# A change to a kernel

A Trainium2 kernel in raw Bass. Each change is traced through the code before it is run; then its result is given, and at the end why.

## The inputs

From the reference program:

~~~python
D_MODEL = 2048
BATCH = 1
SEQ = 256
DEPTH = 1
DEC_BATCH = 8
DEC_SEQ = 4
PAST_LEN = 2048
PAGE_SIZE = 128
HG_HEADS = 16
HG_KDIM = 128
HG_VDIM = D_MODEL // HG_HEADS
HG_CHUNK = 64
ML_HEADS = 8
ML_VDIM = D_MODEL // ML_HEADS
ML_QKDIM = ML_VDIM // 2
ML_CHUNK = 64
D_FF = ((8 * D_MODEL // 3 + 255) // 256) * 256
CONV_W = 3
EPS = 1e-6
HG_KW = HG_HEADS * HG_KDIM
HG_VW = HG_HEADS * HG_VDIM
ML_QKW = ML_HEADS * ML_QKDIM
ML_VW = ML_HEADS * ML_VDIM
IN_SPLITS = (HG_KW, HG_KW, HG_VW, HG_VW, ML_QKW, ML_QKW, ML_VW, ML_HEADS, ML_HEADS, ML_VW, D_MODEL, D_MODEL)
D_IN = sum(IN_SPLITS)
kernel_name = 'hgrn2_mlstm_convffn_adaln_step'
_drawn_inputs = setup_inputs
def setup_inputs(seed: int = 0) -> dict:
    key = jax.random.key(seed)
    ks = jax.random.split(key, 24)
    nrm = lambda k, shape, s: jax.random.normal(k, shape, jnp.float32) * s
    D = D_MODEL
    return {
        'x_prompt': nrm(ks[0], (BATCH, SEQ, D), 1.0),
        'x_sample': nrm(ks[1], (DEC_BATCH, DEC_SEQ, D), 1.0),
        'c_prompt': nrm(ks[2], (BATCH, D), 1.0),
        'c_sample': nrm(ks[3], (DEC_BATCH, D), 1.0),
        'state_hgrn': nrm(ks[4], (DEPTH, DEC_BATCH, HG_HEADS, HG_KDIM, HG_VDIM), 0.5),
        'state_mlstm_C': nrm(ks[5], (DEPTH, DEC_BATCH, ML_HEADS, ML_QKDIM, ML_VDIM), 0.5),
        'state_mlstm_n': nrm(ks[6], (DEPTH, DEC_BATCH, ML_HEADS, ML_QKDIM), 0.5),
        'state_mlstm_m': nrm(ks[7], (DEPTH, DEC_BATCH, ML_HEADS), 1.0),
        'state_conv': nrm(ks[8], (DEPTH, DEC_BATCH, CONV_W - 1, D_FF), 1.0),
        'ada_w': nrm(ks[9], (DEPTH, D, 6 * D), 0.5 * D ** -0.5),
        'ada_b': nrm(ks[10], (DEPTH, 6 * D), 0.02),
        'w_in': nrm(ks[11], (DEPTH, D, D_IN), D ** -0.5),
        'hg_lb_logits': nrm(ks[12], (DEPTH + 1, HG_KW), 0.1),
        'hg_norm_w': 1.0 + nrm(ks[13], (DEPTH, HG_VW), 0.02),
        'ml_i_bias': nrm(ks[14], (DEPTH, ML_HEADS), 0.1),
        'ml_f_bias': jnp.linspace(3.0, 6.0, ML_HEADS, dtype=jnp.float32)[None, :] + nrm(ks[15], (DEPTH, ML_HEADS), 0.1),
        'ml_norm_w': 1.0 + nrm(ks[16], (DEPTH, ML_VW), 0.02),
        'w_out': nrm(ks[17], (DEPTH, D, D), D ** -0.5),
        'conv_w': nrm(ks[18], (DEPTH, CONV_W, D_FF), CONV_W ** -0.5),
        'conv_b': nrm(ks[19], (DEPTH, D_FF), 0.02),
        'w_up': nrm(ks[20], (DEPTH, D, 2 * D_FF), D ** -0.5),
        'w_down': nrm(ks[21], (DEPTH, D_FF, D), D_FF ** -0.5),
        'final_norm_w': 1.0 + nrm(ks[22], (D,), 0.02),
    }
def setup_inputs(seed=0):
    import zlib
    import numpy as np
    out = dict(_drawn_inputs(seed))
    spreads = {}
    factors = {'hg_norm_w': 8.0, 'ml_norm_w': 8.0, 'conv_b': 8.0, 'final_norm_w': 2.829}
    for name, (base, spread) in spreads.items():
        noise = np.random.default_rng([zlib.crc32(name.encode()), seed]).standard_normal(out[name].shape)
        drawn = base * np.exp(spread * noise) if base else spread * noise
        out[name] = __import__('jax').numpy.asarray(drawn.astype(out[name].dtype))
    for name, factor in factors.items():
        out[name] = (out[name] * factor).astype(out[name].dtype)
    return out
~~~

## The kernel

This version passes the check below. Parts that the changes do not touch are left out, as marked.

~~~python
from contextlib import ExitStack
import numpy as np
import concourse.bass as bass
from concourse import mybir
F32 = mybir.dt.float32
F32R = mybir.dt.float32r
I32 = mybir.dt.int32
ALU = mybir.AluOpType
ACT = mybir.ActivationFunctionType
P = 128
D = 2048
KT = D // P
TP = 256
NS = 8
LS = 4
TS = NS * LS
T = TP + TS
TPAD = 3 * P
NB = 1 + NS
EPS = 1e-6
HH = 16
MH = 8
# ... lines 23 to 37 left out
FREE = 1
LEAD = 3
RING = 4
KC = 4
CN = 256
# ... lines 43 to 48 left out
UP_KINDS = "sssa" * 4 + "ssss"
ARING = 2
# ... lines 51 to 58 left out
N_P1 = ml_base(4)
N_P2 = ahead(N_P1, 1, 24, 4)
N_UP = ahead(N_P2, 1, 8, 4)
def up2_base(i):
    return ahead(N_UP, i, 16, 2)
# ... lines 64 to 69 left out
UNITS = 8
# ... lines 71 to 75 left out
A_HG = 16
A_ML = A_HG + 4 * 3
A_UP = A_ML + 4 * 3
# ... lines 79 to 97 left out
def build(nc, x_prompt, x_sample, c_prompt, c_sample, state_hgrn, state_mlstm_C, state_mlstm_n, state_mlstm_m,
# ... lines 99 to 101 left out
    xT_spill = nc.dram_tensor("xT_spill", (P, KT * T), F32).ap()
    x1_spill = nc.dram_tensor("x1_spill", (P, KT * T), F32).ap()
    with ExitStack() as ctx:
        def sb(name, shape, dt=F32, stack=ctx):
            return stack.enter_context(nc.sbuf_tensor(name, shape, dt))
        def sem(name):
            return ctx.enter_context(nc.semaphore(name))
# ... lines 109 to 115 left out
        xh = sb("xh", [P, KT, T], F32R, stack=split)
        xl = sb("xl", [P, KT, T], F32R, stack=split)
# ... lines 118 to 125 left out
        sel = sb("sel", [P, NB])
        mod = sb("mod", [P, 6 * KT, NB])
        par = sb("par", [P, 4, P])
        cst = sb("cst", [P, FT, NS * 2])
# ... lines 130 to 135 stand in the diff
        setup = ExitStack()
        mixer = ExitStack()
        ffn = ExitStack()
        merged = sb("merged", [P, KT, T], stack=mixer)
# ... lines 140 to 215 left out
        md2 = sb("md2", [P, 3], stack=ml_mem)
        mf = sb("mf", [P, 3], stack=ml_mem)
# ... lines 218 to 226 stand in the diff
        early = ExitStack()
        sb("ff_later", [P, 36, T], stack=early)
        araw_up = sb("araw_up", [P, ARING, KC, CN], stack=early)
# ... lines 230 to 232 left out
        AB = 2 + TP + NS * (2 + LS)
# ... lines 234 to 244 left out
        ps = ctx.enter_context(nc.psum_tensor("ps", [P, 2, 2, 512], F32))
        R = ctx.enter_context(nc.psum_tensor("R", [P, 3, 512], F32))
        ab = ctx.enter_context(nc.psum_tensor("ab", [P, 512], F32))
        Rf = R[:].rearrange("p a b -> p (a b)")
        landed = [sem(f"landed{i}") for i in range(RING)]
        hi_done = sem("hi_done")
        lo_done = sem("lo_done")
        used = sem("used")
        a_landed = [sem(f"a_landed{i}") for i in range(ARING)]
        a_used = sem("a_used")
        u_landed = [sem(f"u_landed{i}") for i in range(URING // 2)]
        u_used = sem("u_used")
        ada_rows = sem("ada_rows")
        ada_cols = sem("ada_cols")
        ada_free = sem("ada_free")
        bank_free = [sem("bank_free0"), sem("bank_free1")]
        ld_c, ld_x, ld_par, ld_conv, ld_gw, ld_gs = (sem(n) for n in ("ld_c", "ld_x", "ld_par", "ld_conv", "ld_gw", "ld_gs"))
        const = sem("const")
        c_silu, small_t, small_c = sem("c_silu"), sem("small_t"), sem("small_c")
# ... lines 264 to 270 stand in the diff
        hg = {n: sem("hg_" + n) for n in ("pad", "zero", "fs", "lf", "b", "bm", "exp", "qk", "fr", "cp", "vc", "ac", "sig", "gate",
                                          "kh", "vt", "sc", "kt", "tok", "pt", "vm", "u", "state", "s0", "o", "us", "ss", "rs",
                                          "scaled", "y", "yt", "snew", "out", "st")}
        ml = {n: sem("ml_" + n) for n in ("pad", "zero", "cp", "vc", "sig", "gate", "lr", "bc", "kT", "qk", "mk", "es", "arg",
                                          "dx", "pm", "qi", "vT", "mv", "vm", "c0", "n0", "num", "dn", "ss", "f", "rs", "cs", "y",
# ... lines 276 to 282 stand in the diff
        x2_m, x2_a, x2_sq, x2_acc = (sem(n) for n in ("x2_m", "x2_a", "x2_sq", "x2_acc"))
        y_w, y_t, y_c = sem("y_w"), sem("y_t"), sem("y_c")
        zab = sem("zab")
        ada_v = ada_w[0].rearrange("(kt p) n -> p kt n", p=P)
        win_v = w_in[0].rearrange("(kt p) n -> p kt n", p=P)
        out_v = w_out[0].rearrange("(kt p) n -> p kt n", p=P)
        up_v = w_up[0].rearrange("(kt p) n -> p kt n", p=P)
        down_v = w_down[0].rearrange("(kt p) n -> p kt n", p=P)
# ... lines 291 to 294 left out
        def mid(a, n):
            return a.rearrange("p (a m) -> p a m", a=1).to_broadcast([a.shape[0], n, a.shape[1]])
        def rep_last(a, n):
            return a.rearrange("p (m a) -> p m a", a=1).to_broadcast([a.shape[0], a.shape[1], n])
        def rep3(a, n):
            return a.rearrange("p k (m a) -> p k m a", a=1).to_broadcast([a.shape[0], a.shape[1], a.shape[2], n])
        def seq(a, n):
            return a.rearrange("p (c t) -> p c t", t=n)
        def seq3(a, n):
            return a.rearrange("p k (c t) -> p k c t", t=n)
# ... lines 305 to 324 left out
        def _(sp):
# ... lines 326 to 395 left out
        def _(pe):
            mm = nc.tensor.matmul
# ... lines 398 to 401 left out
            def drain(steps):
                for _ in steps:
                    pass
            def chunk(c, k, first, last, bank, hi, lo, kt0, steps, half=None):
                pe.wait_ge(lo_done, c)
                s = k % RING
                for kk in range(KC):
                    if half is not None and kk % 2 == 0:
                        pe.wait_ge(xlo, half + kk // 2)
                    for m in range(2):
                        cols = slice(P * m, P * (m + 1))
                        o = ps[:, bank, m, 0:T]
                        mm(o, whi[:, s, kk, cols], hi[:, kt0 + kk, :], start=first and kk == 0, stop=False)
                        mm(o, whi[:, s, kk, cols], lo[:, kt0 + kk, :], start=False, stop=False)
                        x = mm(o, wlo[:, s, kk, cols], hi[:, kt0 + kk, :], start=False, stop=last and kk == KC - 1)
                        if kk == KC - 1 and m == 1:
                            x.then_inc(used, 1)
                    next(steps, None)
# ... lines 420 to 423 left out
            def ada_turn(n, acc):
                pe.wait_ge(ada_rows, UNITS + n - A_HG + 1)
# ... lines 426 to 428 left out
            now = [0]
            def turns(order, step, head, i):
                for k, j, _, o in order:
                    while now[0] < k:
                        yield
                    drain(step(j, o, head + j, i))
                    yield
            def stream(N, kinds, a0=None, steps=None, length=4, kt0=0, xparts=None, halves=None, a_ring=araw):
                steps = nothing() if steps is None else steps
                for k, kind in enumerate(kinds):
                    if kind == "s":
                        q = before(kinds, k, "s")
                        now[0] = q
                        b, s = q // length, q % length
                        if s == 0:
# ... lines 444 to 450 stand in the diff
                            pe.wait_ge(ada_free, UNITS + a0 - A_HG + e // 4 + FREE)
                        pe.wait_ge(a_landed[e % ARING], 16 // ARING * before_a(a0) + 16 * (e // ARING + 1))
                        ada_chunk(a_ring[:, e % ARING], e % 4 == 0, e % 4 == 3, ab, KC * (e % 4)).then_inc(a_used, 1)
                    if k >= 2 and kinds[k - 2] == "a" and before(kinds, k - 1, "a") % 4 == 0:
                        ada_turn(a0 + before(kinds, k - 1, "a") // 4 - 1, ab)
                drain(steps)
            pe.sem_inc(used, FREE)
# ... lines 458 to 492 left out
            for u in range(UNITS):
                def tiles(h, u=u):
                    if u == 0 and h == 0:
                        pe.wait_ge(ld_x, 48)
                    if u < 4:
                        kt = 4 * u + h
# ... lines 499 to 679 left out
            pe.wait_ge(ada_free, UNITS + FREE)
# ... lines 681 to 684 left out
            for g, r in enumerate((8, 13, 14)):
                for t in range(2):
                    tr(R[:, 0, 32 * g + MH * t:32 * g + MH * (t + 1)], merged[0:MH, r, P * t:P * (t + 1)])
                x = tr(R[:, 0, 32 * g + 2 * MH:32 * g + 3 * MH], rowpad[:, P * g:P * (g + 1)])
            x.then_inc(row_t, 1)
            pe.wait_ge(row_c, 3)
            with pe.Fori(0, 3) as i:
                stream(hg_base(i + 1), HG_KINDS, A_HG + 3 + 3 * i, turns(in_order(HG_TURNS, HG_DUE_PE), hg_step, 4 * i, i))
            stream(ml_base(0), ML_KINDS, A_ML, turns(in_order(HG_TURNS_ML, HG_DUE_PE), hg_step, 12, 3))
            pe.wait_ge(hg["out"], HH + FREE)
            with pe.Fori(0, 3) as i:
                stream(ml_base(i + 1), ML_KINDS, A_ML + 3 + 3 * i, turns(in_order(ML_TURNS, ML_DUE_PE), ml_step, 2 * i, i))
# ... lines 697 to 710 stand in the diff
                stream(up1_base(i), "s" * 8)
            def down(i, g0=None):
                for u in range(4):
                    pe.wait_ge(bank_free[u % 2], down_base(i)[1] + u // 2 + FREE)
                    for s in range(11):
# ... lines 716 to 718 left out
                        chunk(down_base(i)[0] + k + 1, k, s == 0, s == 10, u % 2, ffh, ffl, KC * s, nothing())
                        if i == 0 and k % 2 == 0 and k < 22:
                            g = k // 2
                            pe.wait_ge(ab_tail, 44 + FREE)
# ... lines 723 to 747 left out
        def _(act):
            A = nc.scalar.activation
            def hi(N, k, first=False):
                s = k % RING
                act.wait_ge(landed[s], 4 * N[0] + 16 * (k // RING + 1))
                if first and k < RING:
                    act.wait_ge(u_used, 4 * (UNITS - 1) + k // 2 + 1)
                else:
                    act.wait_ge(used, N[0] + k - 3 + FREE)
                A(whi[:, s], raw[:, s], ACT.Copy).then_inc(hi_done, 1)
            def ada_rows_of(acc):
                A(arows0[:, :], acc[:, 0:CN], ACT.Copy).then_inc(ada_rows, 1)
# ... lines 760 to 762 left out
            act.dma_start(xtm[0:TS, 2, :], x_sample.rearrange("b t d -> (b t) d")).then_inc(ld_x, 16)
# ... lines 764 to 768 left out
            A(cs[:, :, 1:NB].rearrange("p k b -> p b k"), ab[:, 0:P].rearrange("p (b k) -> p b k", k=KT), ACT.Copy).then_inc(small_c, 1)
            A(cs[:, :, 0:1].rearrange("p k b -> p (k b)"), ab[:, P:P + KT], ACT.Copy).then_inc(small_c, 1)
# ... lines 771 to 795 stand in the diff
                        act.wait_ge(x_t, kt + 1)
                        A(xT[:, kt, :], R[:, kt % 2, 0:T], ACT.Copy).then_inc(x_c, 1)
                    act.wait_ge(x_c, 4 * (u + 1) + X_FREE)
                    A(merged[:, 4 * u:4 * u + 4, :], xT[:, 4 * u:4 * u + 4, :], ACT.Square).then_inc(sq_done, 1)
# ... lines 800 to 802 left out
                A(urows[:, u % 2, :], ps[:, u % 2, 0, :], ACT.Copy).then_inc(ada_rows, 1)
                if u == 0:
# ... lines 805 to 808 left out
                    A(par[:, 3, 0:108], R[:, 2, 3 * P:3 * P + 108], ACT.Copy).then_inc(small_c, 1)
# ... lines 810 to 816 left out
            for g in range(2):
                act.wait_ge(small_t, g + 3)
                A(cst[:, :, 8 * g:8 * g + 8].rearrange("p f r -> p r f"), R[:, 1 + g, 0:8 * FT].rearrange("p (r f) -> p r f", f=FT), ACT.Copy).then_inc(small_c, 1)
# ... lines 820 to 833 stand in the diff
                if q == 9:
                    act.wait_ge(gmm, 1)
                    act.wait_ge(ld_gs, 48)
                    act.wait_ge(xlo, 4)
                    A(r[:, 0, :], R[0:MH, 0, 0:T], ACT.Identity, bias=gb[:, 0:1]).then_inc(row_a, 1)
                    A(r[:, 1, :], R[32:32 + MH, 0, 0:T], ACT.Identity, bias=gb[:, 1:2]).then_inc(row_a, 1)
# ... lines 840 to 842 left out
                    A(r[:, 3, :], r[:, 2, :], ACT.Exp, scale=-1.0).then_inc(row_a, 1)
                    act.wait_ge(row_a, 4)
                    A(r[:, 4, :], r[:, 3, :], ACT.Ln, bias=onec[0:MH, 0:1]).then_inc(row_a, 1)
# ... lines 846 to 849 left out
            def stream(N, kinds, a0=None, evict=None, hook=None, each=None):
                for k, kind in enumerate(kinds):
                    n = before(kinds, k, kind)
                    if kind == "a":
                        if n % 4 == 3:
                            act.wait_ge(a_used, before_a(a0) + n + 1 + FREE)
                            ada_rows_of(ab)
                        continue
                    hi(N, n + LEAD, N is N_HG)
                    if hook is not None:
                        hook(n)
                    if n % 4 == 3 and evict is not None:
                        act.wait_ge(used, N[0] + n + 1 + FREE)
                        evict(n // 4, n // 4 % 2)
                    if each is not None:
                        each(n)
# ... lines 866 to 1001 left out
            with act.Fori(0, 3) as i:
# ... lines 1003 to 1006 left out
                stream(ml_base(i + 1), ML_KINDS, A_ML + 3 + 3 * i, ml_evict(i), hook)
            act.wait_ge(ml["out"], 6 + FREE)
            act.wait_ge(used, N_P1[0] + FREE)
            for g in range(3):
# ... lines 1011 to 1016 stand in the diff
            for g in range(2):
                act.wait_ge(ml["out"], 7 + g + FREE)
# ... lines 1019 to 1031 stand in the diff
                    i = first + n // 8
                    if n % 8 == 3:
                        act.wait_ge(used, N[0] + n + 1 + FREE)
                        act.wait_ge(ff_conv, 6 * i + FREE)
                        act.wait_ge(ab_tail, 2 * i + FREE)
                        A(abuf[:, :, 2:2 + TP], ps[:, 0, :, 0:TP], ACT.Copy).then_inc(ab_ready, 1)
                        A(seq3(abuf[:, :, 2 + TP:AB], 2 + LS)[:, :, :, 2:2 + LS], seq3(ps[:, 0, :, TP:T], LS), ACT.Copy).then_inc(bank_free[0], 1)
                    if n % 8 == 5:
                        act.wait_ge(ff_conv, 6 * (i + 1) + FREE)
                        A(acv[:, :, 0:AB - 2], acv[:, :, 0:AB - 2], ACT.Gelu).then_inc(ff_gelu, 1)
                    if n % 8 == 7:
                        act.wait_ge(bank_free[1], N_UP[1] + i + 1 + FREE)
                        A(ffh[:, bass.ds(2 * i, 2), :], yb[:, :, :], ACT.Copy).then_inc(ff_hi, 1)
# ... lines 1045 to 1075 left out
        def _(dve):
            TT, TSC, STT = nc.vector.tensor_tensor, nc.vector.tensor_scalar, nc.vector.scalar_tensor_tensor
# ... lines 1078 to 1090 left out
            def stream(N, kinds, a0=None, hook=None, each=None):
                for k, kind in enumerate(kinds):
                    n = before(kinds, k, "s")
                    if kind == "s":
                        lo(N, n + LEAD, N is N_HG)
                        if hook is not None:
                            hook(n)
                    if k >= 2 and kinds[k - 2] == "a" and before(kinds, k - 1, "a") % 4 == 0:
                        ada_block(a0 + before(kinds, k - 1, "a") // 4 - 1, ab, ada_free)
                    if kind == "s" and each is not None:
                        each(n)
# ... lines 1102 to 1113 left out
            def normalise(nth, src, tmp, g):
                TT(tmp[:, 4 * g:4 * g + 4, :], src[:, 4 * g:4 * g + 4, :], mid(rstd[:, :], 4), ALU.mult).then_inc(xn_done, 1)
            def samples(nth, tmp, g, shift, scale):
                a, b = 4 * g, 4 * g + 4
                m = 4 * (nth - 1) + g
                dve.wait_ge(xn_done, m + 1)
                v = seq3(tmp[:, a:b, TP:T], LS)
                TT(v, v, rep3(mod[:, scale + a:scale + b, 1:NB], LS), ALU.mult).then_inc(md_s, 1)
                dve.wait_ge(md_s, 2 * m + 1)
                TT(v, v, rep3(mod[:, shift + a:shift + b, 1:NB], LS), ALU.add).then_inc(md_s, 1)
            def low_parts(nth, tmp, g):
                dve.wait_ge(xhi, (0 if nth == 1 else 9) + g + 1)
                TT(xl[:, 4 * g:4 * g + 4, :], tmp[:, 4 * g:4 * g + 4, :], xh[:, 4 * g:4 * g + 4, :].bitcast(F32), ALU.subtract).then_inc(xlo, 1)
# ... lines 1127 to 1141 left out
            TSC(lbc[:, 0, :], lsum, 1.0, None, ALU.subtract).then_inc(lb_d, 1)
            TSC(lbc[:, 1, :], lsum, -1.0, 1.0, ALU.mult, ALU.add).then_inc(lb_d, 1)
            dve.wait_ge(gw_hi, 1)
            TT(gwl[:, :, :], gw[:, :, :], gwh[:, :, :].bitcast(F32), ALU.subtract).then_inc(gw_lo, 1)
            low_parts(1, merged, 0)
            low_parts(1, merged, 1)
            unit(5)
            dve.wait_ge(ada_free, 6 + FREE)
            samples(1, merged, 2, 0, KT)
            low_parts(1, merged, 2)
            unit(6)
            unit(7)
            dve.wait_ge(ada_free, UNITS + FREE)
            samples(1, merged, 3, 0, KT)
            lo(N_HG, 0, True)
# ... lines 1157 to 1176 stand in the diff
                cnt[0] += 1
                ins.then_inc(row_d, 1)
                dve.wait_ge(row_d, cnt[0])
            def gate_rows(q):
                nM = seq(LR[:, TP:T], LS)
                if q == 9:
                    dve.wait_ge(row_a, 5)
                    dve.wait_ge(const, CONST_ALL)
                    row(TSC(r[:, 5, :], r[:, 1, :], 0.0, None, ALU.min))
# ... lines 1186 to 1226 left out
            def hg_step(j, o, n, i):
                h = n
                if o == "pt":
                    count = known(dve, n + 1)
# ... lines 1231 to 1332 left out
            def parts(a, b, n):
                dve.wait_ge(xhi, n)
                TT(xl[:, a:b, :], merged[:, a:b, :], xh[:, a:b, :].bitcast(F32), ALU.subtract).then_inc(xlo, 1)
            for g in range(3):
                parts(4 * g, 4 * g + 4, 4 + g + 1)
            def gate(u):
                return mod[:, 2 * KT + 2 * u:2 * KT + 2 * u + 2, :]
            def first_part(n):
                if n % 3 == 2:
                    u = n // 3
                    if u == 0:
                        dve.wait_ge(ml["cp"], 2 * 4)
                        dve.wait_ge(ml["vc"], 4)
                        dve.wait_ge(ml["gate"], 4)
                        dve.wait_ge(ada_free, UNITS + 8 + FREE)
                    b, kt = u % 2, slice(2 * u, 2 * u + 2)
                    dve.wait_ge(used, N_P1[0] + n + 1 + FREE)
                    TT(mixo[:, kt, 0:TP], ps[:, b, :, 0:TP], gate(u)[:, :, 0:1].to_broadcast([P, 2, TP]), ALU.mult).then_inc(x1_m, 1)
                    TT(seq3(mixo[:, kt, TP:T], LS), seq3(ps[:, b, :, TP:T], LS), rep3(gate(u)[:, :, 1:NB], LS), ALU.mult).then_inc(bank_free[b], 1)
            def hook(k):
                for j, o in due_at(k, OUT_TURNS, OUT_DUE):
                    ml_step(j, o, 6 + j, 3)
# ... lines 1355 to 1373 stand in the diff
            def up_stream(N, kinds, a0, first):
                def each(n):
                    i = first + n // 8
                    if n % 8 == 4:
                        dve.wait_ge(bank_free[0], N_UP[1] + i + 1 + FREE)
                        dve.wait_ge(ab_lead, i + 1)
                        for m in range(2):
                            c1 = bass.ds(2 * i + m, 1)
                            TSC(acv[:, m, 0:AB - 2], abuf[:, m, 0:AB - 2], cw[0][:, c1], cb[:, c1], ALU.mult, ALU.add).then_inc(ff_conv, 1)
                        for w in (1, 2):
                            for m in range(2):
                                c1 = bass.ds(2 * i + m, 1)
                                dve.wait_ge(ff_conv, 6 * i + 2 * (w - 1) + m + 1 + FREE)
                                STT(acv[:, m, 0:AB - 2], abuf[:, m, w:w + AB - 2], cw[w][:, c1], acv[:, m, 0:AB - 2], ALU.mult, ALU.add).then_inc(ff_conv, 1)
                    if n % 8 == 7:
                        dve.wait_ge(used, N[0] + n + 1 + FREE)
                        dve.wait_ge(ff_gelu, i + 1)
                        dve.wait_ge(ff_lo, i + FREE)
                        TT(yb[:, :, 0:TP], acv[:, :, 0:TP], ps[:, 1, :, 0:TP], ALU.mult).then_inc(ff_y, 1)
                        for m in range(2):
                            x = TT(seq(yb[:, m, TP:T], LS), seq(acv[:, m, 2 + TP:AB], 2 + LS)[:, :, 0:LS], seq(ps[:, 1, m, TP:T], LS), ALU.mult)
                            x.then_inc((ff_y, bank_free[1])[m], 1)
                        dve.wait_ge(ff_hi, i + 1)
                        TT(ffl[:, bass.ds(2 * i, 2), :], yb[:, :, :], ffh[:, bass.ds(2 * i, 2), :].bitcast(F32), ALU.subtract).then_inc(ff_lo, 1)
# ... lines 1398 to 1402 left out
            def down(i):
                for k in range(44):
                    if i == 0 or k + LEAD < 44:
                        lo(down_base(i), k + LEAD)
                    if k % 11 == 10:
                        b = 4 * i + k // 11
                        kt = slice(2 * b, 2 * b + 2)
                        g2 = mod[:, 5 * KT + 2 * b:5 * KT + 2 * b + 2, :]
                        if b == 0:
                            dve.wait_ge(back_1, 16)
                            dve.wait_ge(ada_free, UNITS + 32 + FREE)
                        dve.wait_ge(used, down_base(i)[0] + k + 1 + FREE)
# ... lines 1415 to 1417 left out
                        TT(do[:, :, 0:TP], ps[:, b % 2, :, 0:TP], g2[:, :, 0:1].to_broadcast([P, 2, TP]), ALU.mult).then_inc(x2_m, 1)
                        TT(seq3(do[:, :, TP:T], LS), seq3(ps[:, b % 2, :, TP:T], LS), rep3(g2[:, :, 1:NB], LS), ALU.mult).then_inc(bank_free[b % 2], 1)
                        dve.wait_ge(bank_free[b % 2], N_DOWN[1] + b // 2 + 1 + FREE)
                        TT(x1f[:, kt, :], x1f[:, kt, :], do, ALU.add).then_inc(x2_a, 1)
            down(0)
            down(1)
            dve.wait_ge(rs_done, 6)
            for kt in range(KT):
                STT(yT[:, kt, :], x1f[:, kt, :], par[:, 1, 32 + kt:33 + kt], rstd[:, :], ALU.mult, ALU.mult).then_inc(y_w, 1)
            for e in range(1, 12, 2):
                dve.wait_ge(y_t, e + 1)
                dve.wait_ge(y_c, e)
                w = P if e < 8 else TS
                nc.vector.tensor_copy(ytm[0:w, e // 4, 512 * (e % 4):512 * (e % 4) + 512], R[0:w, e % 3, :]).then_inc(y_c, 1)
# ... lines 1432 to 1438 stand in the diff
                cnt[0] += 1
                ins.then_inc(const, 1)
# ... lines 1441 to 1445 left out
            cst_(nc.gpsimd.memset(ones[:, :], 1.0))
# ... lines 1447 to 1501 left out
            def ready(s, count):
                count = known(pool, count)
# ... lines 1504 to 1531 left out
            def hg_heads(i, n0, front=None):
# ... lines 1533 to 1539 left out
                for j in range(4):
# ... lines 1541 to 1547 left out
                    G(S0[:, :, :], S0[:, :, :], rep_last(AC[:, 3, j, :], P), ALU.mult).then_inc(hg["scaled"], 1)
# ... lines 1549 to 1559 left out
            def ml_gate(i):
                ready(ml["sig"], i + 1)
                G(mWG[:, :, :], mSG[:, 0:4, :], mSG[:, 4:8, :], ALU.mult).then_inc(ml["gate"], 1)
            def ml_load(n):
# ... lines 1564 to 1570 stand in the diff
                for j in range(2):
                    n = n0 + j
                    ready(ml["mv"], 2 * (n + 1))
                    G(mVM[:, :, :], mid(mV[:, 2, 0:MV], 2), rep_last(rmask[:, :], MV), ALU.mult).then_inc(ml["vm"], 1)
                    ready(ml["c0"], 16 * (n + 1))
                    ready(ml["num"], n + 1)
                    G(C0[:, :, :], C0[:, :, :], rep_last(es[:, TS:TS + NS], MV + 1), ALU.mult).then_inc(ml["cs"], 1)
# ... lines 1578 to 1585 stand in the diff
                    pool.dma_start(C_p[0, 0, bass.ds(n, 1)].rearrange("o k v -> (o k) v"), Cp[:, :]).then_inc(ml["st"], 16)
                    if j == 0:
                        ml_load(n + 1)
            n0v = par[:, 3, 44:108].rearrange("p (b h) -> p b h", h=MH)
# ... lines 1590 to 1599 left out
            for a in (dx[:, TPAD:4 * P], mQz[:, :, :]):
                nc.gpsimd.memset(a, 0.0).then_inc(ml["zero"], 1)
            nc.gpsimd.memset(mV[:, :, MV:MV + 1], 1.0).then_inc(ml["zero"], 1)
# ... lines 1603 to 1629 stand in the diff
                count = known(pool, 6 * i + FREE)
                pool.wait_ge(const, CONST_ALL)
                pool.wait_ge(ff_conv, count)
                leads = seq3(abuf[:, :, 2 + TP:AB], 2 + LS)
                pool.wait_ge(ab_tail, 2 * i + FREE)
                for m in range(2):
                    x = nc.gpsimd.tensor_copy(seq(abuf[:, m, 2 + TP:AB], 2 + LS)[:, :, 0:2], cst[:, bass.ds(2 * i + m, 1), :].rearrange("p o (b j) -> p (o b) j", j=2))
                x.then_inc(ab_lead, 1)
                count = known(pool, N_UP[1] + i + 1 + FREE)
                pool.wait_ge(const, CONST_ALL)
                pool.wait_ge(bank_free[0], count)
                nc.gpsimd.tensor_copy(tails[:, bass.ds(2 * i, 2), 0:2], abuf[:, :, TP:TP + 2]).then_inc(ab_tail, 1)
                for m in range(2):
                    x = nc.gpsimd.tensor_copy(tails[:, bass.ds(2 * i + m, 1), 2:].rearrange("p o (b j) -> p (o b) j", j=2), seq(abuf[:, m, 2 + TP:AB], 2 + LS)[:, :, LS:LS + 2])
                x.then_inc(ab_tail, 1)
            pool.wait_ge(used, N_DOWN[0] + FREE)
# ... lines 1646 to 1652 stand in the diff
                        pool.wait_ge(tl_c, g + 1)
                        pool.dma_start(cv_p[0, 0, :, 512 * g:512 * g + 512], cts[0:2, g % 2, :]).then_inc(st_cv[g % 2], 16)
                        pool.dma_start(cv_s[0].rearrange("b j f -> (b j) f")[:, 512 * g:512 * g + 512], cts[2:2 + NS * 2, g % 2, :]).then_inc(st_cv[g % 2], 16)
                pool.wait_ge(x2_sq, b + 1)
                pool.wait_ge(x2_acc, b)
                G(sqf[:, :, :], sqf[:, :, :], sqd[:, :, :], ALU.add).then_inc(x2_acc, 1)
# ... lines 1659 to 1677 left out
~~~

## The check

Each version is built for the chip and then run in the instruction-level simulator with its race detector on. The run must end, and the outputs must be finite and agree with the reference within bounds. A version can fail by a data race, a semaphore race, a deadlock, NaN or inf, wrong values, a read of memory that it has not written, or a refusal by the build. The simulator fills memory that was never written with NaN and refuses most reads of bytes that still belong to an earlier tile. The race detector takes semaphore waits and drains, with what follows from them, as order. Queue order serves between TensorE's matmuls and transposes, except in the row-tile case below; on another engine it does not order a compute instruction's write after an earlier compute instruction's read, whatever the distance. It also counts as data races, when nothing orders them, two engines on one PSUM bank and 32-partition quadrant, reads included; two matmuls from different row tiles of one tiling mode into one bank and quadrant; and two Pool instructions in which different Q7 cores both read or both write the same 16 partitions, the cores being counted from each operand's start partition. A wait on an engine's compute instruction covers its earlier compute instructions. Most reads of SBUF or PSUM bytes last written under another tensor's name are refused, padding included.

## Change 1, to the kernel above

~~~diff
--- before.py
+++ after.py
@@ -130,6 +130,7 @@
         ident = sb("ident", [P, P])
         ones = sb("ones", [P, P])
         epsc = sb("epsc", [P, 1])
+        warm = sb("warm", [P, 1])
         onec = sb("onec", [P, 1])
         rstd = sb("rstd", [P, T])
         lnms = sb("lnms", [P, T])
@@ -218,9 +219,8 @@
         ml_mem.close()
         post = ExitStack()
         mixo = sb("mixo", [P, KT, T], stack=post)
-        xT2 = sb("xT2", [P, KT, T], stack=post)
-        sqacc = sb("sqacc", [P, 4, T], stack=post)
-        x1s = sb("x1s", [P, 2, 2, TS], stack=post)
+        x1q = sb("x1q", [P, KT, T], stack=post)
+        x1s = sb("x1s", [P, KT, TS], stack=post)
         post.close()
         mixer.close()
         ffh = sb("ffh", [P, FT, T], F32R, stack=ffn)
@@ -264,7 +264,7 @@
         x_t, x_c = sem("x_t"), sem("x_c")
         sq_done, ms_done, rs_done, xn_done = (sem(n) for n in ("sq_done", "ms_done", "rs_done", "xn_done"))
         sc_one, md_p, md_s, xhi, xlo = (sem(n) for n in ("sc_one", "md_p", "md_s", "xhi", "xlo"))
-        back_x, spill_1, back_1 = (sem(n) for n in ("back_x", "spill_1", "back_1"))
+        back_x, back_x2, spill_1, back_1 = (sem(n) for n in ("back_x", "back_x2", "spill_1", "back_1"))
         lb_a, lb_d = sem("lb_a"), sem("lb_d")
         gw_hi, gw_lo, gmm, row_a, row_d, row_t, row_c = (sem(n) for n in ("gw_hi", "gw_lo", "gmm", "row_a", "row_d", "row_t", "row_c"))
         st_n, st_y, st_cv = sem("st_n"), sem("st_y"), [sem("st_cv0"), sem("st_cv1")]
@@ -276,7 +276,7 @@
                                           "yt", "stp", "hh", "out", "st1", "c1", "cn", "st2", "c2", "st")}
         row_p = sem("row_p")
         n_t, n_c = sem("n_t"), sem("n_c")
-        x1_m, x1_p, x1_a, x1_sq, x1_acc = (sem(n) for n in ("x1_m", "x1_p", "x1_a", "x1_sq", "x1_acc"))
+        x1_m, x1_pre, x1_c, x1_s, x1_sq = (sem(n) for n in ("x1_m", "x1_pre", "x1_c", "x1_s", "x1_sq"))
         ab_ready, ab_lead, ab_tail = sem("ab_ready"), sem("ab_lead"), sem("ab_tail")
         ff_conv, ff_gelu, ff_y, ff_hi, ff_lo = (sem(n) for n in ("ff_conv", "ff_gelu", "ff_y", "ff_hi", "ff_lo"))
         tl_t, tl_c = sem("tl_t"), sem("tl_c")
@@ -444,7 +444,7 @@
                             pe.wait_ge(bank_free[b % 2], N[1] + b // 2 + FREE)
                         if xparts is not None and b == 0:
                             pe.wait_ge(xlo, xparts + s + 1)
-                        chunk(N[0] + q + 1, q, s == 0, s == length - 1, b % 2, xh, xl, kt0 + KC * s, steps, halves if q == 0 else None)
+                        chunk(N[0] + q + 1, q, s == 0, s == length - 1, b % 2, xh, xl, kt0 + KC * s, steps, None if halves is None or b else halves + 2 * q)
                     else:
                         e = before(kinds, k, "a")
                         if e % 4 == 0:
@@ -697,14 +697,20 @@
             stream(N_P1, "s" * 24, steps=turns(in_order(OUT_TURNS, OUT_DUE_PE), ml_step, 6, 3), length=3, xparts=4)
             pe.wait_ge(ml["c2"], MH + FREE)
             nc.tensor.transpose(R[0:NB * MH, 1, 0:P], nnew[:].rearrange("p a b -> p (a b)"), ident[:, :]).then_inc(n_t, 1)
-            stream(N_P2, "s" * 8, length=1, kt0=12, halves=8)
-            pe.wait_ge(x1_acc, 3 + FREE)
-            for t in range(8):
-                if t == 4:
-                    pe.wait_ge(x1_sq, 4)
-                x = mm(R[:, 0, 0:T], ones[:, :], sqacc[:, t, :] if t < 4 else mixo[:, 8 + t, :], start=t == 0, stop=t == 7)
-            x.then_inc(ms_done, 1)
-            stream(up2_base(0), UP_KINDS, A_UP, xparts=9, a_ring=araw_up)
+            def sums():
+                for k0, kts, count in ((4, range(0, 4), 1), (6, range(4, 8), 2), (7, range(8, 12), 3), (7, range(12, 14), 4), (7, range(14, 16), 5)):
+                    while now[0] < k0:
+                        yield
+                    pe.wait_ge(x1_sq, count)
+                    for kt in kts:
+                        x = mm(R[:, 0, 0:T], ones[:, :], x1q[:, kt, :], start=kt == 0, stop=kt == KT - 1)
+                    if count == 5:
+                        x.then_inc(ms_done, 1)
+                    yield
+            squared = sums()
+            stream(N_P2, "s" * 8, steps=(next(squared, None) if now[0] < 7 else None for _ in range(16)), length=1, kt0=12, halves=8)
+            drain(squared)
+            stream(up2_base(0), UP_KINDS, A_UP, halves=10, a_ring=araw_up)
             with pe.Fori(1, 8) as i:
                 stream(up2_base(i), UP_KINDS, A_UP + i, a_ring=araw_up)
             with pe.Fori(0, 6) as i:
@@ -771,25 +777,32 @@
             def root(nth, src, scale):
                 act.wait_ge(ms_done, nth)
                 if nth > 1:
-                    act.wait_ge(xn_done, 4 * (nth - 1))
+                    act.wait_ge(xn_done, 4 if nth == 2 else 12)
                 A(lnms[:, :], src, ACT.Ln, bias=epsc[:, 0:1], scale=scale).then_inc(rs_done, 1)
                 act.wait_ge(rs_done, 2 * nth - 1)
                 A(rstd[:, :], lnms[:, :], ACT.Exp, scale=-0.5).then_inc(rs_done, 1)
-            def modulate(nth, tmp, shift, scale, groups=range(4)):
-                if nth == 2:
-                    act.wait_ge(sc_one, 1)
+            def modulate(groups):
                 for g in groups:
-                    if nth == 1:
-                        act.wait_ge(ada_free, 2 * g + 2 + FREE)
-                    act.wait_ge(xn_done, 4 * (nth - 1) + g + 1)
+                    act.wait_ge(ada_free, 2 * g + 2 + FREE)
+                    act.wait_ge(xn_done, g + 1)
                     for kt in range(4 * g, 4 * g + 4):
-                        x = A(tmp[:, kt, 0:TP], tmp[:, kt, 0:TP], ACT.Identity, bias=mod[:, shift + kt, 0:1], scale=mod[:, scale + kt, 0:1])
+                        x = A(merged[:, kt, 0:TP], merged[:, kt, 0:TP], ACT.Identity, bias=mod[:, kt, 0:1], scale=mod[:, KT + kt, 0:1])
                     x.then_inc(md_p, 1)
-                    act.wait_ge(md_p, 4 * (nth - 1) + g + 1)
-                    act.wait_ge(md_s, 2 * (4 * (nth - 1) + g + 1))
-                    if g == 0 and nth == 2:
+                    act.wait_ge(md_p, g + 1)
+                    act.wait_ge(md_s, 2 * (g + 1))
+                    A(xh[:, 4 * g:4 * g + 4, :], merged[:, 4 * g:4 * g + 4, :], ACT.Copy).then_inc(xhi, 1)
+            def modulate_2():
+                act.wait_ge(sc_one, 1)
+                for h in range(KT // 2):
+                    act.wait_ge(xn_done, 4 + h + 1)
+                    for kt in range(2 * h, 2 * h + 2):
+                        x = A(merged[:, kt, 0:TP], merged[:, kt, 0:TP], ACT.Identity, bias=mod[:, 3 * KT + kt, 0:1], scale=mod[:, 4 * KT + kt, 0:1])
+                    x.then_inc(md_p, 1)
+                    act.wait_ge(md_p, 4 + h + 1)
+                    act.wait_ge(md_s, 8 + (3 if h < 2 else 6))
+                    if h == 0:
                         act.wait_ge(used, N_UP[0] + FREE)
-                    A(xh[:, 4 * g:4 * g + 4, :], tmp[:, 4 * g:4 * g + 4, :], ACT.Copy).then_inc(xhi, 1)
+                    A(xh[:, 2 * h:2 * h + 2, :], merged[:, 2 * h:2 * h + 2, :], ACT.Copy).then_inc(xhi, 1)
             def unit(u):
                 if u < 4:
                     for kt in range(4 * u, 4 * u + 4):
@@ -820,14 +833,14 @@
             act.wait_ge(ld_gw, 32)
             act.wait_ge(const, CONST_ALL)
             A(gwh[:, :, :], gw[:, :, :], ACT.Copy).then_inc(gw_hi, 1)
-            modulate(1, merged, 0, KT, (0, 1))
+            modulate((0, 1))
             unit(5)
-            modulate(1, merged, 0, KT, (2,))
+            modulate((2,))
             unit(6)
             unit(7)
             hi(N_HG, 0, True)
             hi(N_HG, 1, True)
-            modulate(1, merged, 0, KT, (3,))
+            modulate((3,))
             hi(N_HG, 2, True)
             r = merged[0:MH]
             def gate_rows(q):
@@ -1011,6 +1024,9 @@
                 A(xh[:, 4 * g:4 * g + 4, :], merged[:, 4 * g:4 * g + 4, :], ACT.Copy).then_inc(xhi, 1)
             def hook(k):
                 ml_prologue(k, 3)
+                if k == 3:
+                    act.wait_ge(xlo, 7)
+                    act.dma_start(merged[:, 0:12, :].rearrange("p a b -> p (a b)"), xT_spill[:, 0:12 * T]).then_inc(back_x, 16)
                 for j, o in due_at(k, OUT_TURNS, OUT_DUE):
                     ml_step(j, o, 6 + j, 3)
             stream(N_P1, "s" * 24, hook=hook)
@@ -1019,13 +1035,28 @@
                 A(xh[:, 12 + 2 * g:14 + 2 * g, :], merged[:, 12 + 2 * g:14 + 2 * g, :], ACT.Copy).then_inc(xhi, 1)
             act.wait_ge(n_t, 1)
             A(ntok[:, :], R[0:NB * MH, 1, 0:P], ACT.Copy).then_inc(n_c, 1)
-            def squares(n):
-                if n % 2:
-                    act.wait_ge(x1_a, n + 1)
-                    A(mixo[:, 2 * n - 2:2 * n + 2, :], xT2[:, 2 * n - 2:2 * n + 2, :], ACT.Square).then_inc(x1_sq, 1)
-            stream(N_P2, "s" * 8, each=squares)
+            def square(a, b):
+                A(x1q[:, a:b, :], mixo[:, a:b, :], ACT.Square).then_inc(x1_sq, 1)
+            def each(u):
+                act.wait_ge(used, N_P2[0] + u + 1 + FREE)
+                A(x1s[:, 2 * u:2 * u + 2, :], ps[:, u % 2, :, TP:T], ACT.Copy).then_inc(x1_c, 1)
+                if u == 1:
+                    act.wait_ge(xlo, 9)
+                    act.dma_start(merged[:, 12:16, :].rearrange("p a b -> p (a b)"), xT_spill[:, 12 * T:16 * T]).then_inc(back_x2, 16)
+                if u in (2, 4, 6):
+                    g = u // 2 - 1
+                    for b in range(2):
+                        act.wait_ge(bank_free[b], N_P2[1] + g + 1 + FREE)
+                    act.wait_ge(x1_s, 2 * (g + 1))
+                    square(4 * g, 4 * g + 4)
+            stream(N_P2, "s" * 8, each=each)
+            A(warm[:, :], epsc[:, :], ACT.Ln)
+            for u in (6, 7):
+                act.wait_ge(bank_free[u % 2], N_P2[1] + u // 2 + 1 + FREE)
+                act.wait_ge(x1_s, 2 * (u - 2))
+                square(2 * u, 2 * u + 2)
             root(2, R[:, 0, 0:T], 1.0 / D)
-            modulate(2, mixo, 3 * KT, 4 * KT)
+            modulate_2()
             act.wait_ge(spill_1, 16)
             def up_stream(N, kinds, first, a0=None):
                 def each(n):
@@ -1157,20 +1188,32 @@
             lo(N_HG, 1, True)
             low_parts(1, merged, 3)
             lo(N_HG, 2, True)
-            def modulate(nth, src, tmp, shift, scale):
-                dve.wait_ge(rs_done, 2 * nth)
-                for p in range(2):
-                    dve.wait_ge(bank_free[p], N_UP[1] + FREE)
-                dve.wait_ge(ada_free, UNITS + A_UP - A_HG + FREE)
-                TSC(mod[:, scale:scale + KT, :], mod[:, scale:scale + KT, :], 1.0, None, ALU.add).then_inc(sc_one, 1)
-                dve.wait_ge(sc_one, 1)
-                for g in range(4):
-                    normalise(nth, src, tmp, g)
-                    samples(nth, tmp, g, shift, scale)
-                    if g >= 2:
-                        low_parts(nth, tmp, g - 2)
-                low_parts(nth, tmp, 2)
-                low_parts(nth, tmp, 3)
+            def modulate_2():
+                shift, scale = 3 * KT, 4 * KT
+                def normalise_2(h):
+                    t = slice(2 * h, 2 * h + 2)
+                    TT(merged[:, t, 0:TP], mixo[:, t, 0:TP], mid(rstd[:, 0:TP], 2), ALU.mult).then_inc(xn_done, 1)
+                def samples_2(a, b, done):
+                    v = merged[:, a:b, TP:T]
+                    TT(v, mixo[:, a:b, TP:T], mid(rstd[:, TP:T], b - a), ALU.mult).then_inc(md_s, 1)
+                    dve.wait_ge(md_s, done + 1)
+                    TT(seq3(v, LS), seq3(v, LS), rep3(mod[:, scale + a:scale + b, 1:NB], LS), ALU.mult).then_inc(md_s, 1)
+                    dve.wait_ge(md_s, done + 2)
+                    TT(seq3(v, LS), seq3(v, LS), rep3(mod[:, shift + a:shift + b, 1:NB], LS), ALU.add).then_inc(md_s, 1)
+                def low_parts_2(h):
+                    t = slice(2 * h, 2 * h + 2)
+                    dve.wait_ge(xhi, 9 + h + 1)
+                    TT(xl[:, t, :], merged[:, t, :], xh[:, t, :].bitcast(F32), ALU.subtract).then_inc(xlo, 1)
+                dve.wait_ge(rs_done, 4)
+                normalise_2(0)
+                samples_2(0, 4, 8)
+                normalise_2(1)
+                low_parts_2(0)
+                samples_2(4, KT, 11)
+                for h in range(2, KT // 2):
+                    normalise_2(h)
+                    low_parts_2(h - 1)
+                low_parts_2(KT // 2 - 1)
             r = merged[0:MH]
             cnt = [0]
             def row(ins):
@@ -1355,19 +1398,27 @@
             stream(N_P1, "s" * 24, hook=hook, each=first_part)
             for g in range(2):
                 parts(12 + 2 * g, 14 + 2 * g, 8 + g)
+            dve.wait_ge(ada_free, UNITS + A_UP - A_HG + FREE)
+            TSC(mod[:, 4 * KT:5 * KT, :], mod[:, 4 * KT:5 * KT, :], 1.0, None, ALU.add).then_inc(sc_one, 1)
+            def second_samples(a, b, done):
+                TT(seq3(x1s[:, a:b, :], LS), seq3(x1s[:, a:b, :], LS), rep3(mod[:, 2 * KT + a:2 * KT + b, 1:NB], LS), ALU.mult).then_inc(x1_s, 1)
+                dve.wait_ge(x1_s, done + 1)
+                TT(mixo[:, a:b, TP:T], mixo[:, a:b, TP:T], x1s[:, a:b, :], ALU.add).then_inc(x1_s, 1)
             def second_part(u):
-                b, kt = u % 2, slice(2 * u, 2 * u + 2)
-                dve.wait_ge(used, N_P2[0] + u + 1 + FREE)
-                dve.wait_ge(x1_m, u + 1)
-                dve.wait_ge(bank_free[b], N_P1[1] + u // 2 + 1 + FREE)
+                b = u % 2
+                dve.wait_ge(x1_c, u + 1)
+                dve.wait_ge(x1_pre, u + 1)
                 for m in range(2):
-                    STT(mixo[:, 2 * u + m, 0:TP], ps[:, b, m, 0:TP], gate(u)[:, m, 0:1], mixo[:, 2 * u + m, 0:TP], ALU.mult, ALU.add).then_inc(x1_p, 1)
-                TT(seq3(x1s[:, b], LS), seq3(ps[:, b, :, TP:T], LS), rep3(gate(u)[:, :, 1:NB], LS), ALU.mult).then_inc(bank_free[b], 1)
-                dve.wait_ge(bank_free[b], N_P2[1] + u // 2 + 1 + FREE)
-                TT(mixo[:, kt, TP:T], mixo[:, kt, TP:T], x1s[:, b], ALU.add).then_inc(x1_p, 1)
+                    x = STT(mixo[:, 2 * u + m, 0:TP], ps[:, b, m, 0:TP], gate(u)[:, m, 0:1], mixo[:, 2 * u + m, 0:TP], ALU.mult, ALU.add)
+                x.then_inc(bank_free[b], 1)
+                if u < 6:
+                    if u % 2:
+                        second_samples(2 * u - 2, 2 * u + 2, u - 1)
+                else:
+                    second_samples(2 * u, 2 * u + 2, 2 * (u - 3))
             stream(N_P2, "s" * 8, each=second_part)
-            modulate(2, xT2, mixo, 3 * KT, 4 * KT)
-            dve.wait_ge(zab, 2)
+            modulate_2()
+            dve.wait_ge(zab, 1)
             dve.wait_ge(spill_1, 16)
             cb = par[:, 1, 48:92]
             cw = [par[:, 2, 0:44], par[:, 2, 44:88], par[:, 3, 0:44]]
@@ -1432,7 +1483,7 @@
         @block.gpsimd
         def _(pool):
             G, SEL = nc.gpsimd.tensor_tensor, nc.gpsimd.affine_select
-            for s in (ml["out"], x1_acc, ab_tail):
+            for s in (ml["out"], ab_tail):
                 pool.sem_inc(s, FREE)
             cnt = [0]
             def cst_(ins):
@@ -1564,7 +1615,7 @@
                 ready(ml["st"], 32 * (n + 1))
                 pool.dma_start(C0[:, :, 0:MV], state_mlstm_C[0].rearrange("b h k v -> h k b v")[bass.ds(n, 1)].rearrange("o k b v -> (o k) b v")).then_inc(ml["c0"], 16)
                 nc.gpsimd.tensor_copy(C0[:, :, MV:MV + 1], n0v[:, :, bass.ds(n, 1)]).then_inc(ml["n0"], 1)
-            def ml_heads(i, n0, then=None):
+            def ml_heads(i, n0):
                 ml_prologue(i)
                 ml_load(n0)
                 ml_gate(i)
@@ -1578,8 +1629,6 @@
                     ready(ml["hh"], 4 * (n + 1))
                     mg = merged[:, bass.ds(2 * n, 2), :]
                     G(mg, mg, hh[:, :, :], ALU.add).then_inc(ml["out"], 1)
-                    if then is not None and j == 1:
-                        then()
                     ready(ml["cn"], 3 * (n + 1))
                     ready(ml["c2"], n + 1 + FREE)
                     pool.dma_start(C_s[0].rearrange("b h k v -> h k b v")[bass.ds(n, 1)].rearrange("o k b v -> (o k) b v"), C0[:, :, 0:MV]).then_inc(ml["st"], 16)
@@ -1603,27 +1652,20 @@
             pool.wait_ge(ml["zero"], 3)
             with pool.Fori(0, 3) as i:
                 ml_heads(i, 2 * i)
-            def x_back():
-                pool.wait_ge(ml["out"], MH + FREE)
-                pool.dma_start(xT2[:].rearrange("p a b -> p (a b)"), xT_spill).then_inc(back_x, 16)
-            ml_heads(3, 6, x_back)
-            nc.gpsimd.memset(sqacc[:, :, :], 0.0).then_inc(zab, 1)
-            pool.wait_ge(back_x, 16)
+            ml_heads(3, 6)
             for u in range(8):
                 kt = slice(2 * u, 2 * u + 2)
-                pool.wait_ge(x1_p, 3 * (u + 1))
-                G(xT2[:, kt, :], xT2[:, kt, :], mixo[:, kt, :], ALU.add).then_inc(x1_a, 1)
-                if u % 2 and u < 7:
-                    pool.wait_ge(zab, 1)
-                    pool.wait_ge(x1_sq, u // 2 + 1)
-                    pool.wait_ge(x1_acc, u // 2 + FREE)
-                    G(sqacc[:, :, :], sqacc[:, :, :], mixo[:, 2 * u - 2:2 * u + 2, :], ALU.add).then_inc(x1_acc, 1)
-            pool.wait_ge(x1_a, 8)
-            pool.dma_start(x1_spill, xT2[:].rearrange("p a b -> p (a b)")).then_inc(spill_1, 16)
+                pool.wait_ge(back_x if u < 6 else back_x2, 16)
+                pool.wait_ge(bank_free[u % 2], N_P1[1] + u // 2 + 1 + FREE)
+                G(mixo[:, kt, :], mixo[:, kt, :], merged[:, kt, :], ALU.add).then_inc(x1_pre, 1)
+            for b in range(2):
+                pool.wait_ge(bank_free[b], N_P2[1] + 4 + FREE)
+            pool.wait_ge(x1_s, 10)
+            pool.dma_start(x1_spill, mixo[:].rearrange("p a b -> p (a b)")).then_inc(spill_1, 16)
             pool.wait_ge(n_c, 1)
             pool.dma_start(n_p[0, 0], ntok[0:MH, :]).then_inc(st_n, 16)
             pool.dma_start(n_s[0].rearrange("b h d -> (b h) d"), ntok[MH:, :]).then_inc(st_n, 16)
-            pool.wait_ge(xlo, 13)
+            pool.wait_ge(xlo, 17)
             pool.wait_ge(st_n, 32)
             nc.gpsimd.memset(abuf[:, :, 0:2], 0.0).then_inc(zab, 1)
             with pool.Fori(0, 22) as i:
@@ -1646,7 +1688,7 @@
             pool.dma_start(x1f[:].rearrange("p a b -> p (a b)"), x1_spill).then_inc(back_1, 16)
             pool.wait_ge(ff_lo, 22 + FREE)
             nc.gpsimd.memset(sqf[:, :, :], 0.0).then_inc(zab, 1)
-            pool.wait_ge(zab, 3)
+            pool.wait_ge(zab, 2)
             for b in range(8):
                 for g in range(11):
                     if b < 2 and g // 6 == b:
~~~

### Trace

**Step 1. Hunks in order.**
- SBUF: `warm` [P,1] is added. `xT2`, `sqacc` and the small `x1s` give way to `x1q` [P,16,288] and `x1s` [P,16,32].
- Semaphores: `back_x2`, `x1_pre`, `x1_c`, `x1_s` are new; `x1_p`, `x1_a`, `x1_acc` go.
- PE: `halves` now works per chunk of b == 0. `sums()` accumulates x1q into R bank 0. `up2_base(0)` uses `halves=10`.
- ACT: `root` gets new xn_done counts. `modulate` is split, and `modulate_2` works on merged by pairs. Two reloads of xT_spill go into merged. The stream does sample copies and squares, and a bare Ln comes after it.
- DVE: `modulate_2`, an earlier `sc_one`, `second_samples`, a new `second_part`, and zab 1.
- Pool: no x1_acc seed and no `then`. It does mixo += merged, spills mixo, and waits xlo 17 and zab 2.

**Step 2. Space and aliasing.** The post stack was 18432+18432+4608+512 = 41984 bytes and is now 18432+18432+2048 = 38912, so it shrinks; warm adds one word per partition. x1q takes the old xT2 range, and x1s lies inside the old sqacc range. Could x1s, written by ACT, hit ml memory still in use? ACT's first write waits `used` N_P2[0]+1, and PE passed `ml["c2"], MH + FREE` before that chunk. Its `xlo` 9 also needs `ml["out"]` 8. The old sqacc memset followed the C_s/C_p DMA issue with no wait on their completion, so a C0 or Cp buffer there would have raced already. The ml layout is in left-out lines; nothing printed contradicts this.

**Step 3. Reload into merged[0:12].** At k = 3 ACT runs `act.wait_ge(xlo, 7)`. xlo had 4 from the first norm and then 5, 6, 7 from `parts`, so DVE has read tiles 0..11 and ACT's own xh copies preceded that. Pool's writes to tiles 0..11 ended with `ml["out"]` 6, awaited earlier. Heads 6 and 7 write tiles 12..15 only. For those, `xlo` 9 follows outs 7 and 8. The order of the xT_spill write before this read is in left-out lines; ACT's waits do follow Pool's progress through ml.

**Step 4. x1_pre.** Pool waits back_x for u < 6 (tiles 0..11) and back_x2 for u = 6, 7 (tiles 12..15), matching the two slices. It also waits `bank_free[u % 2], N_P1[1] + u // 2 + 1`, which the second write of `first_part` increments, so both halves of mixo exist. DVE then waits `x1_pre, u + 1`. Does anything circle? back_x2 is issued at ACT u = 1, which needs only `used` and xlo 9; Pool's u = 6 comes later. There is no cycle.

**Step 5. PSUM in second_part.** ACT copies ps[:, b, :, TP:T] after `used`; DVE reads the same banks only after `x1_c` u+1, and the increment of bank_free is on the second STT. So ACT, DVE and the next PE write are serial. The increments per bank stay four, so N_UP[1] is unchanged.

**Step 6. x1_s counts.** At u = 1, done = 0 gives 2; u = 3 gives 4; u = 5 gives 6; u = 6 with done 6 gives 8; u = 7 gives 10. ACT squares wait 2, 4, 6 (u = 2, 4, 6), then 8 and 10. At u = 2 the bank_free waits name DVE's u = 0 and 1, which need only x1_c 1 and 2, already posted. At u = 6 they name u = 4 and 5. That is satisfiable. The second add of each group waits for `done + 1`.

**Step 7. sums().** `next(steps, None)` runs four times a chunk, so a 16-element generator is spent after chunks 0..3, where now[0] ≤ 3 and the first group wants 4. Does work go missing? `drain(squared)` runs the whole generator afterwards with now[0] = 7, so all five groups are issued, starting at kt 0 and stopping at 15. The overlap may be lost, the sum is not. x1_sq values 1..5 match tiles 4, 8, 12, 14, 16. R bank 0's earlier ml readers on ACT and DVE precede the square that PE awaits. ms_done rises once, to 2 in total, which `root(2)` wants.

**Step 8. Second norm counters.** xn_done goes 4 to 12, and `root` waits 4 then 12. md_p goes 4+h+1. md_s goes 8 → 11 → 14, and ACT waits 11 for h < 2 and 14 after. xhi was 4+3+2 = 9, hence 9+h+1. xlo goes 9 to 17. PE waits 10+2q+kk//2: q = 0 gives 10, 11; q = 1 gives 12, 13; q = 3 gives 16, 17, exactly tile pair 2q+kk//2. N_P2 with length 1 applies `halves` only at b = 0, giving 8 and 9.

**Step 9. Deadlock inside modulate_2.** DVE: normalise 0, samples (0..4), normalise 1, low 0. Low 0 waits xhi 10, for which ACT needs xn_done 5 and md_s 11, both posted. Then samples (4..16) reach 14, and h = 2 normalises before low 1. ACT h = 2 needs xn_done 7 and md_s 14. At the end, low 7 waits xhi 17. Each wait is met.

**Step 10. Data hazards there.** normalise_2 overwrites merged, which Pool read for x1_pre; DVE waited x1_pre 8. It reads mixo without writing it, so the spill of mixo runs beside it safely. samples_2 reads mod after the early TSC with no direct sc_one wait; DVE's `wait_ge(x1_s, done + 1)` is on a later DVE instruction and covers the TSC. xh's first overwrite waits `used, N_UP[0]`, and xl follows xhi. The third root's overwrite of rstd waits xn_done 12, after both samples reads.

**Step 11. Early TSC.** ada_free UNITS+24 means 40 blocks of 256 columns, five times 2048, which covers 4*KT:5*KT. DVE issues those blocks before N_P1 (P1 and P2 have no "a"), so the wait ends.

**Step 12. Spill and ffn memory.** Pool spills after bank_free +4 on both banks and x1_s 10, so mixo is final. ACT and DVE wait spill_1 before up_stream. Pool's abuf memset waits xlo 17 but not spill_1. Could abuf lie on mixo? ffh alone is 50688 bytes from the mixer's base, and abuf is declared after AB; if ffl, in left-out lines, precedes it, abuf starts at or beyond 101376 bytes. mixo is the first third of a post region, so reaching that is unlikely, but the offset is not printed. x1s and x1q reads ended before xlo 17.

**Step 13. Small operands.** `warm` is written by ACT only and never read; epsc is set under const, awaited earlier, and Ln(1e-6) is finite. x1q is fully written before PE reads it. Operands are fp32 in SBUF, with one PSUM input per STT. zab loses the sqacc memset, so 1 and 2 are consistent.

**Step 14. Weighing.** No printed line yields a fault. The riskiest new access is the DMA over merged[:, 0:12] during N_P1, closed by `act.wait_ge(xlo, 7)`. What remains open is the unseen placement of abuf against the spilled mixo, and the ml memory under x1s. The forecast is a pass.

Verdict before the run: it passes the check (chance of passing: 80 in 100).

### Result

The version passed the check. It also gave the right result on a Trainium2 chip.

## Why change 1 passed

A near version failed with a semaphore race:

~~~text
SemaphoreRace: Activation (I-12854) increments semaphore 141:back_x from 16 to 32 and is not ordered after Pool (I-16443)'s wait for it >= 16, which can be met by Activation (I-12740) (incremented it to 16) and also by this update: on hardware the wait may pass after either.
~~~

From that version to this one:

~~~diff
--- before.py
+++ after.py
@@ -265,5 +265,5 @@
         sq_done, ms_done, rs_done, xn_done = (sem(n) for n in ("sq_done", "ms_done", "rs_done", "xn_done"))
         sc_one, md_p, md_s, xhi, xlo = (sem(n) for n in ("sc_one", "md_p", "md_s", "xhi", "xlo"))
-        back_x, spill_1, back_1 = (sem(n) for n in ("back_x", "spill_1", "back_1"))
+        back_x, back_x2, spill_1, back_1 = (sem(n) for n in ("back_x", "back_x2", "spill_1", "back_1"))
         lb_a, lb_d = sem("lb_a"), sem("lb_d")
         gw_hi, gw_lo, gmm, row_a, row_d, row_t, row_c = (sem(n) for n in ("gw_hi", "gw_lo", "gmm", "row_a", "row_d", "row_t", "row_c"))
@@ -1043,5 +1043,5 @@
                 if u == 1:
                     act.wait_ge(xlo, 9)
-                    act.dma_start(merged[:, 12:16, :].rearrange("p a b -> p (a b)"), xT_spill[:, 12 * T:16 * T]).then_inc(back_x, 16)
+                    act.dma_start(merged[:, 12:16, :].rearrange("p a b -> p (a b)"), xT_spill[:, 12 * T:16 * T]).then_inc(back_x2, 16)
                 if u in (2, 4, 6):
                     g = u // 2 - 1
@@ -1656,5 +1656,5 @@
             for u in range(8):
                 kt = slice(2 * u, 2 * u + 2)
-                pool.wait_ge(back_x, 16 if u < 6 else 32)
+                pool.wait_ge(back_x if u < 6 else back_x2, 16)
                 pool.wait_ge(bank_free[u % 2], N_P1[1] + u // 2 + 1 + FREE)
                 G(mixo[:, kt, :], mixo[:, kt, :], merged[:, kt, :], ALU.add).then_inc(x1_pre, 1)
~~~

The change now fetches the saved x in two DMAs: tiles 0 to 11 during N_P1 under `act.wait_ge(xlo, 7)`, tiles 12 to 15 at u == 1 of N_P2 under `act.wait_ge(xlo, 9)`. Pool adds them into mixo.

The easiest place to break is Pool's wait. In the near version both DMAs raised `back_x`, and Pool waited `16 if u < 6 else 32`. The second DMA is ordered neither after Pool's wait for 16 nor after the first DMA's completion, so the message reports that Activation's increment "from 16 to 32 … is not ordered after" Pool's wait and that either update can meet it. Likely those are the DMAs for tiles 12 to 15 and 0 to 11.

The deciding rule is the message's: a wait must not be meetable by different unordered increments. The DMA page gives the chip's reason: a DMA's +16 is counted by engines that finish independently, so two DMAs in flight on one semaphore can fill each other's count. Pool could then add merged tiles before they land. That harm is not run.

`back_x if u < 6 else back_x2` gives each DMA its own semaphore, so 16 means exactly one landed transfer.

The reuse of merged is closed too: xlo 7 follows the reads of tiles 0 to 11, xlo 9 those of 12 to 15.

The trace in hindsight. The forecast was right. Step 4 decided it: back_x covers u below 6 and back_x2 covers u = 6 and 7, "matching the two slices". It checked data and deadlock there but never said why two semaphores are needed, the point on which the near version failed; Step 14 named the merged reload as riskiest, closed by xlo 7, and left the semaphore out.

Step 10's "DVE waited x1_pre 8" holds: `second_part` waits `x1_pre, u + 1`, which reaches 8 at u = 7, before modulate_2. Step 6 is false in "need only x1_c 1 and 2": `second_part` also waits `x1_pre, u + 1`, which Pool raises after back_x and the N_P1 counts of bank_free; those need nothing from ACT's u = 2, so the wait still ends. Step 12 is false in "the first third": mixo is 18432 of the 38912 bytes of post, nearly half.

Steps 2, 3 and 12 rested on left-out lines: the ml memory under x1s, the xT_spill write, and abuf against mixo. The pass settles these for the simulator, and the chip gave the right result.

To carry over. When one DMA is split into two that may be in flight together and a reader waits for the first part alone, check that each part raises its own semaphore rather than successive counts of one.
